# A change to a kernel

A Trainium2 kernel in raw Bass. Each change is traced through the code before it is run; then its result is given, and at the end why.

## The inputs

From the reference program:

~~~python
D_MODEL = 1024
BATCH = 1
SEQ = 512
DEPTH = 2
DEC_BATCH = 8
DEC_SEQ = 8
PAST_LEN = 2048
PAGE_SIZE = 128
N_EVEN = (DEPTH + 1) // 2
N_ODD = DEPTH // 2
ALPHA = (2 * DEPTH) ** 0.25
BETA = (8 * DEPTH) ** -0.25
LN_EPS = 1e-5
RMS_EPS = 1e-6
F32 = jnp.float32
A_WIDTH = D_MODEL // 2
POOL_WINDOWS = (2, 4, 8, 16)
A_GROUPS = len(POOL_WINDOWS)
A_GROUP_DIM = A_WIDTH // A_GROUPS
POOL_BUF = max(POOL_WINDOWS) - 1
B_WIDTH = D_MODEL // 2
B_HEADS = 4
B_HEAD_DIM = B_WIDTH // B_HEADS
CHUNK = 128
EVEN_IN = A_WIDTH + 2 * B_WIDTH
C_WIDTH = D_MODEL // 2
C_HEAD_DIM = 64
C_HEADS = C_WIDTH // C_HEAD_DIM
C_DECAY_LORA = 64
C_ICLR_LORA = 64
C_GATE_LORA = 128
C_COLS = 3 * C_WIDTH + C_DECAY_LORA + C_ICLR_LORA + C_GATE_LORA
RWKV_GN_EPS = 64e-5
D_HEADS = 8
D_NOPE = 64
D_ROPE = 32
D_VDIM = 64
Q_LORA = 256
KV_LORA = 128
D_WIDTH = D_HEADS * D_VDIM
D_COLS = Q_LORA + KV_LORA + D_ROPE
ODD_IN = C_COLS + D_COLS
MLA_SCALE = (D_NOPE + D_ROPE) ** -0.5
ROPE_BASE = 10000.0
~~~

The reference program's inputs, by name, type and shape:

~~~text
x_prompt: float32 [1, 512, 1024]
x_sample: float32 [8, 8, 1024]
state_pool_buf: float32 [1, 8, 15, 512]
state_rwkv: float32 [1, 8, 8, 64, 64]
state_shift: float32 [1, 8, 1, 1792]
cache_ckv: float32 [1, 160, 128, 128]
cache_kpe: float32 [1, 160, 128, 32]
page_table: int32 [8, 16]
ln_g: float32 [2, 2, 1024]
ln_b: float32 [2, 2, 1024]
w_in_even: float32 [1, 1024, 1536]
pool_w: float32 [1, 4, 128, 128]
pool_scale: float32 [1, 512]
sgu_ln_g: float32 [1, 512]
sgu_ln_b: float32 [1, 512]
sgu_w: float32 [1, 4, 128, 128]
sgu_b: float32 [1, 4, 128]
w_out_even: float32 [1, 1024, 1024]
w_in_odd: float32 [1, 1024, 2208]
rwkv_mu: float32 [1, 1792]
rwkv_w0: float32 [1, 512]
rwkv_w2: float32 [1, 64, 512]
rwkv_a0: float32 [1, 512]
rwkv_a2: float32 [1, 64, 512]
rwkv_g2: float32 [1, 128, 512]
rwkv_kk: float32 [1, 512]
rwkv_ka: float32 [1, 512]
rwkv_rk: float32 [1, 512]
rwkv_gn_g: float32 [1, 512]
rwkv_gn_b: float32 [1, 512]
mla_gq: float32 [1, 256]
mla_gkv: float32 [1, 128]
mla_wuq: float32 [1, 256, 768]
mla_wuk: float32 [1, 8, 128, 64]
mla_wuv: float32 [1, 8, 128, 64]
w_out_odd: float32 [1, 1024, 1024]
w_router: float32 [1024, 16]
router_bias: float32 [16]
w_gate: float32 [2, 16, 1024, 256]
w_up: float32 [2, 16, 1024, 256]
w_down: float32 [2, 16, 256, 1024]
~~~

## The kernel

This version passes the check below. Parts that the changes do not touch are left out, as marked.

~~~python
from contextlib import ExitStack
import numpy as np
import concourse.bass as bass
from concourse import mybir
ALU = mybir.AluOpType
ACT = mybir.ActivationFunctionType
AX = mybir.AxisListType
F32 = mybir.dt.float32
P = 128
D_MODEL = 1024
KC = D_MODEL // P
SEQ = 512
# ... lines 13 to 16 left out
NT = len(ROWS)
# ... lines 18 to 40 left out
DECAY = float(np.exp(-0.5))
# ... lines 42 to 47 left out
def constant_table():
# ... lines 49 to 97 left out
    put("iota", np.tile(np.arange(N_EXP) - float(N_EXP), (P, 1)))
# ... lines 99 to 113 left out
LAYERS = 2
# ... lines 115 to 127 left out
    before = lambda *names: [(name, t - 1, 0) for name in names] if t > 0 else []
    after = lambda *names: halves(t + 1, *names)
# ... lines 130 to 137 left out
    before = lambda *names: [(name, t - 1, 0) for name in names]
# ... lines 139 to 191 left out
for layer in range(LAYERS):
# ... lines 193 to 255 left out
for layer in range(LAYERS):
# ... lines 257 to 375 left out
def program(nc, A, outs):
    ctx = ExitStack()
    with ctx:
# ... lines 379 to 432 left out
        ln_affine = sem("ln_affine")
        ln_scaled = sem("ln_scaled")
# ... lines 435 to 452 left out
        scattered = [sem(f"scattered{k}") for k in range(LAYERS)]
# ... lines 454 to 458 left out
        gathered = [[sem(f"gathered{k}{i}") for i in range(NT)] for k in range(LAYERS)]
# ... lines 460 to 540 left out
            def step(ins):
                count[0] += 1
                ins.then_inc(s, 1)
                eng.wait_ge(s, count[0])
# ... lines 545 to 591 left out
        s1 = view(work, o, NT)
# ... lines 593 to 734 left out
        oS = small[:, 4 * NS + P:4 * NS + 2 * P]
        peak = view(stat, 350, 8)
        rsum = view(stat, 358, 4)
        rinv = view(stat, 362, 4)
        off = view(stat, 366, 1)
        max5 = view(stat, 368, 4, 5)
        sum5 = view(stat, 388, 5)
        rinvS = view(stat, 394, 1)
        peakS = view(stat, 396, 1)
        ofpair = lambda n: bank(n, 2, NH, DEC_T)
        table = ctx.enter_context(nc.sbuf_tensor("table", [1, DEC_B * NPG], mybir.dt.int32))
        by_batch = nc.dram_tensor("by_batch", [DEC_B, P, 2, KEYS_W], F32).ap()
        def tok(tile):
            return slice(P * tile, P * tile + ROWS[tile])
        def store(eng, dst, src):
            n_stores[0] += 1
            eng.dma_start(dst, src).then_inc(stored, 16)
        block = ctx.enter_context(nc.Block())
        @block.sync
        def _(sp):
            def load(n, last_job):
                if last_job is not None:
                    take(sp, last_job)
                if BLOCKS[n][0][0] != "scratch":
                    sp.dma_start(slot(n, SLOT), A["stream"][ROW_AT[n]]).then_inc(slot_loaded[n % NSLOT], 16)
            def load_spare(layer, j):
                sp.dma_start(sparse_slot(layer, j, SLOT), A["stream"][ROW_AT[FIRST_EXPERT_BLOCK[layer] + j]])\
                    .then_inc(spare_loaded[layer][j % NSPARSE], 16)
            def load_xT(tile):
                sp.dma_start(xT[:, :, tok(tile)], A["xT"][:, KC * P * tile:KC * P * tile + KC * ROWS[tile]]
                             .rearrange("p (c t) -> p c t", c=KC)).then_inc(xT_loaded[tile], 16)
            load_xT(0)
            n = 0
            while n < len(BLOCKS):
                key = BLOCKS[n][0]
                if n == 2:
                    for tile in range(1, NT):
                        load_xT(tile)
                if n == 3:
                    sp.dma_start(const[:, :], A["const"]).then_inc(const_loaded, 16)
                if n == 5:
                    sp.dma_start(x_t[:, :], A["x"]).then_inc(x_loaded, 16)
                if key == ("scratch", 0):
                    sp.wait_ge(table_loaded, 16)
                    for b in range(DEC_B):
                        for i in range(NPG):
                            page = sp.value_load(table[0:1, b * NPG + i:b * NPG + i + 1], min_val=0,
                                                 max_val=A["pages"].shape[0] - 1)
                            sp.dma_start(by_batch[b, :, :, P * i:P * i + P],
                                         A["pages"][bass.ds(page, 1), :, :].rearrange("o p (w n) -> (o p) w n", w=2))\
                                .then_inc(batch_gathered[b], 16)
                            g, at = i // 4, NPG * P + P * (i % 4)
                            sp.dma_start(by_batch[b, D_ROPE * g:D_ROPE * g + D_ROPE, 0, at:at + P],
                                         A["pages_kpe"][bass.ds(page, 1), :, :].rearrange("o r n -> (o r) n"))\
                                .then_inc(batch_gathered[b], 16)
                if key[0] in ("w_gu", "w_down") and n - NSLOT >= FIRST_EXPERT_BLOCK[key[1]]:
                    layer = key[1]
                    rest = range(n, FIRST_EXPERT_BLOCK[layer] + 3 * N_EXP)
                    take(sp, job(f"{layer}.p{NT - 1}"))
                    for j in (NSLOT, NSLOT + 1):
                        load_spare(layer, j)
                    flag = is_crowded(sp, layer)
                    with sp.If(flag > 0):
                        for m in rest:
                            load(m, BLOCKS[m - NSLOT][1])
                    with sp.Else():
                        sp.wait_ge(scattered[layer], 32 * NT)
                        for i in range(2):
                            sp.wait_ge(xg_loaded[layer][i], 16)
                        for j in range(NSLOT + 2, 3 * N_EXP):
                            if j >= NSPARSE:
                                take(sp, ejob(layer, (j - NSPARSE) // 3, "D1" if (j - NSPARSE) % 3 == 2 else "GU"))
                            load_spare(layer, j)
                        first = job(f"{layer}.e0")
                        used = len(SPARSE_ORDER)
                        landed(sp, first + used - NBANK, NBANK)
                        for b in range(NBANK):
                            skipped = sum(1 for m in range(first + used, first + DENSE - 2 * NT) if m % NBANK == b)
                            sp.sem_inc(filled[b], skipped)
                            sp.sem_inc(emptied[b], skipped)
                        at = FIRST_EXPERT_BLOCK[layer]
                        for i in range(NSLOT):
                            sp.sem_inc(slot_loaded[i], 16 * sum(1 for j in range(NSLOT, 3 * N_EXP) if (at + j) % NSLOT == i))
                    n = rest.stop
                    continue
                load(n, BLOCKS[n - NSLOT][1] if n >= NSLOT else None)
                n += 1
        @block.gpsimd
        def _(pool):
            def ln_params(k):
                pool.dma_start(lnp[:, :], A["ln"][k].partition_broadcast(P)).then_inc(ln_loaded, 16)
            def pool_mixture(layer):
                pool.wait_ge(rows_cleared, 16)
                pool.wait_ge(early_rows, layer + 1)
                for tile in range(NT):
                    if tile == BATCHES[1][0]:
                        pool.wait_ge(rows_ready, layer + 1)
                    r = ROWS[tile]
                    for k in range(2):
                        pool.indirect_dma_start(
                            out=xrows, out_offset=bass.IndirectOffsetOnAxis(ap=rowi[0:r, 2 * tile + k:2 * tile + k + 1], axis=0),
                            in_=x[0:r, tile, :], in_offset=None).then_inc(scattered[layer], 16)
                flag = is_crowded(pool, layer)
                with pool.If(flag > 0):
                    pool.nop()
                with pool.Else():
                    for e in range(LAST_E):
                        landed(pool, ejob(layer, e, "D0"), 2)
                        pool.dma_start(yrows[P * e:P * e + P, :], yS[:, e % NYS, :]).then_inc(y_stored[layer][e % NYS], 16)
                    for i in range(NYS):
                        pool.wait_ge(y_stored[layer][i], 16 * ((LAST_E - 1 - i) // NYS + 1))
                    pool.wait_ge(last_cleared, 16)
                    for tile in range(NT):
                        r = ROWS[tile]
                        for k in range(2):
                            pool.indirect_dma_start(
                                out=yg[tile][k][0:r], out_offset=None, in_=yrows,
                                in_offset=bass.IndirectOffsetOnAxis(ap=rowi[0:r, 2 * tile + k:2 * tile + k + 1], axis=0))\
                                .then_inc(gathered[layer][tile], 16)
            def recurrence():
                pool.wait_ge(scaled_ready, 2 * NT)
                for tile in range(NT):
                    r = ROWS[tile]
                    d = of_tile[tile % 2]
                    for half in range(2):
                        one = c("ident64", r).unsqueeze(1).broadcast_to([r, 4, HD])
                        landed(pool, rec("bA", tile, half), 1)
                        pool.tensor_tensor(d["XA"][0:r, half], one, d["Nd"][0:r, half], ALU.subtract).then_inc(x0_ready, 1)
                    take(pool, rec("kA", tile, 1))
                    for a in (beta, kappa):
                        if tile < SAMPLE:
                            at = a[:, :, tok(tile)].rearrange("p j (c t) -> p j c t", c=2)
                            by = dec[:, :, 2 * tile:2 * tile + 2].unsqueeze(3).broadcast_to([P, 4, 2, CH])
                        else:
                            at = a[:, :, tok(tile)].rearrange("p j (b t) -> p j b t", b=DEC_B)
                            by = decS.unsqueeze(3).broadcast_to([P, 4, DEC_B, DEC_T])
                        pool.tensor_tensor(at, at, by, ALU.mult).then_inc(decayed, 1)
                    if tile < SAMPLE:
                        if tile > 0:
                            landed(pool, rec("EQ", tile - 1, 0), 2)
                        one = c("ident64").unsqueeze(1).unsqueeze(1).broadcast_to([P, 4, 2, HD])
                        by = dec[:, :, 2 * tile:2 * tile + 2].unsqueeze(3).broadcast_to([P, 4, 2, HD])
                        pool.tensor_tensor(diag, one, by, ALU.mult).then_inc(diag_ready, 1)
                    else:
                        for name in ("M", "kA"):
                            landed(pool, rec(name, LAST, 0), 2)
                        for name in ("tokV", "tokA"):
                            landed(pool, rec(name, LAST), 1)
                        pool.dma_start(xs[:, ML_AT:ML_AT + 7, 0:512], A["mla"].rearrange("p (k n) -> p k n", k=7))\
                            .then_inc(mla_loaded, 16)
                        take(pool, rec("pT", tile))
                        by = decS.unsqueeze(3).broadcast_to([P, 4, DEC_B, HD])
                        pool.tensor_tensor(stateS, stateS, by, ALU.mult).then_inc(state_decayed, 1)
            def load_keys(b):
                pool.wait_ge(batch_gathered[b], 32 * NPG)
                if b >= NPGB:
                    take(pool, job(f"Sb{(b - NPGB) // 2}", 3))
                pool.dma_start(pages_at[b % NPGB][:, 0:KEYS_W], by_batch[b, :, 0, :]).then_inc(keys_loaded[b % NPGB], 16)
            def load_values(b):
                if b >= NPGB:
                    take(pool, job(f"Ob{(b - NPGB) // 2}"))
                pool.dma_start(pages_at[b % NPGB][:, KEYS_W:KEYS_W + NPG * P], by_batch[b, :, 1, 0:NPG * P])\
                    .then_inc(values_loaded[b % NPGB], 16)
            def place_queries(pair):
                if pair >= 2:
                    take(pool, job(f"S{4 * pair - 5}", 1))
# ... lines 901 to 1557 left out
                            for s, b in enumerate((2 * at, 2 * at + 1)):
                                i = pe.matmul(bank(n + g)[rows[s], :], qpeS[of, b].rearrange("p h t -> p (h t)"),
                                              kr[b % NPGB][of, :], start=False, stop=True, tile_position=(32 * g, HD * s))
                            done(i, n + g)
                elif name == "Tb":
                    before = job(f"Sb{at}")
                    landed(pe, before, 4)
                    for g in range(5):
                        claim(pe, n + g)
                        for k in range(4 if g < 4 else 0):
                            i = pe.transpose(bank(n + g, 4, P)[:, k, :], sS[:, g, P * k:P * k + P], ident)
                        if g == 4:
                            i = pe.transpose(bank(n + g)[0:NS, 0:P], sOwn, ident)
                        done(i, n + g)
                elif name == "Ob":
                    landed(pe, job(f"Tb{at}"), 5)
                    for b in (2 * at, 2 * at + 1):
                        pe.wait_ge(values_loaded[b % NPGB], 16 * (b // NPGB + 1))
                    claim(pe, n)
                    for k in range(NPG):
                        for s, b in enumerate((2 * at, 2 * at + 1)):
                            pe.matmul(bank(n)[rows[s], 0:P], pTs[:, k, rows[s]], kv[b % NPGB][:, k, :],
                                      start=(k == 0), stop=False)
                    for s in range(2):
                        i = pe.matmul(bank(n)[rows[s], 0:P], pTo[0:NS, rows[s]], ckv[0:NS, NT - 1, :], start=False, stop=True)
                    done(i, n)
                elif name == "oT":
                    landed(pe, job(f"Ob{at}"), 1)
                    claim(pe, n)
                    done(pe.transpose(bank(n)[:, 0:P], oS, ident), n)
                elif name == "1.o":
                    for u in range(N_UNIT if at == 0 else 0):
                        landed(pe, job(f"O{u}"), 1)
                    half_output(1, 0, at)
                elif name == "1.p":
                    half_output(1, 1, at)
                elif name == "ydS":
                    for k in range(DEC_B // 2):
                        landed(pe, job(f"oT{k}"), 1)
                    claim(pe, n)
                    for h in range(NH):
                        i = pe.matmul(bank(n)[rows[h % 2], NS * (h // 2):NS * (h // 2) + NS], wuv[:, HD * h:HD * h + HD],
                                      oTs[:, h].rearrange("p b t -> p (b t)"), start=True, stop=True)
                    done(i, n)
                else:
                    assert False, name
            if LAYERS > 1:
                odd()
                mixture(1)
        @block.scalar
        def _(act):
            step = stepper(act, act_step)
            def copy_xT(name, tile):
                for g in range(2):
                    n = job(name, g)
                    take(act, n)
                    give(act.copy(xT[:, 4 * g:4 * g + 4, tok(tile)], bank(n, 4, P)[:, :, 0:ROWS[tile]]), n)
            def norm(k, tile):
                i, r = NT * k + tile, ROWS[tile]
                act.wait_ge(ln_var, i + 1)
                act.activation(rstd[0:r, tile:tile + 1], rstd[0:r, tile:tile + 1], ACT.Sqrt).then_inc(ln_std, 1)
                act.wait_ge(ln_affine, i + 1)
                act.activation(x[0:r, tile, :], acc[0:r, tile, :], ACT.Identity, bias=nmr[0:r, tile:tile + 1],
                               scale=rstd[0:r, tile:tile + 1]).then_inc(ln_scaled, 1)
            def router_scores(layer, batch):
                a, b = BATCHES[batch]
                act.wait_ge(logits_ready, 2 * layer + batch + 1)
                act.activation(score[:, a:b, :], logit[:, a:b, :], ACT.Sigmoid).then_inc(scores_ready, 1)
            def mixture(layer):
                L = f"{layer}."
                for tile in range(NT):
                    if (layer, tile) != (1, 0):
                        norm(2 * layer, tile)
                    if tile == 3:
                        router_scores(layer, 0)
                    copy_xT(f"{L}mT{tile}", tile)
                router_scores(layer, 1)
                act.wait_ge(ln_done, (2 * layer + 1) * NT)
                for tile in range(NT):
                    r = ROWS[tile]
                    act.activation(acc[0:r, tile, :], x[0:r, tile, :], ACT.Copy, scale=ALPHA).then_inc(acc_scaled, 1)
                flag = is_crowded(act, layer)
                with act.If(flag > 0):
                    for e in range(N_EXP):
                        for m in range(2):
                            for s, (a, nn) in enumerate(SPLITS):
                                n = job(f"{L}e{e}", 4 * m + 2 * s)
                                take(act, n)
                                give(act.activation(hg[:, e % 2, m, a:a + nn], bank(n)[:, 0:nn], ACT.Silu), n)
                with act.Else():
                    def load_rows(e):
                        act.dma_start(xg[:, e % NXG, :], xrows[P * e:P * e + P, :]).then_inc(xg_loaded[layer][e % NXG], 16)
                    def copy_output(e):
                        if e >= NYS:
                            act.wait_ge(y_stored[layer][e % NYS], 16 * (e // NYS))
                        for half in range(2 if e == LAST_E else 1):
                            n = ejob(layer, e, f"D{half}")
                            take(act, n)
                            give(act.copy(yS[:, e % NYS, 512 * half:512 * half + 512], bank(n)), n)
                    act.wait_ge(scattered[layer], 32 * NT)
                    for e in range(NXG):
                        load_rows(e)
                    for e in range(-1, N_EXP + 1):
                        if e + 1 < N_EXP:
                            n = ejob(layer, e + 1, "T0")
                            take(act, n)
                            give(act.copy(xgT[:, (e + 1) % 2, 0:4, :], bank(n, 4, P)), n)
                        if e == 1:
                            n = ejob(layer, LAST_E, "G0")
                            take(act, n)
                            give(act.copy(work[:, 4 * D_MODEL:4 * D_MODEL + 4 * P], bank(n)), n)
                        if e > 0:
                            n = ejob(layer, e - 1, "HT")
                            take(act, n)
                            give(act.copy(hTS[:, (e - 1) % 2, :, :], bank(n, 2, P)), n)
                        if e == LAST_E:
                            copy_output(e - 1)
                        if 0 <= e < N_EXP:
                            n = ejob(layer, e, "GU")
                            take(act, n)
                            if e > 0:
                                landed(act, ejob(layer, e - 1, "GU"), 1)
                            act.activation(hgS, bank(n)[:, 0:D_EXP], ACT.Silu).then_inc(silu_done[layer], 1)
                            if e + NXG < N_EXP:
                                take(act, ejob(layer, e, "T1"))
                                load_rows(e + NXG)
                        if e > 0 and e != LAST_E:
                            copy_output(e - 1)
            def gate(m):
                for s, (a, nn) in enumerate(HALVES):
                    n = au_job(m, s)
                    take(act, n)
                    give(act.activation(uT[:, m - 4, a:a + nn], bank(n)[:, 0:nn], ACT.Gelu), n)
            def pool_group(g):
                for s, (a, nn) in enumerate(SPLITS):
                    n = job(f"pool{g}", s)
                    take(act, n)
                    give(act.activation(cat[:, g, a:a + nn], bank(n)[:, 0:nn], ACT.Copy, scale=pscale[:, g:g + 1]), n)
            for tile in range(NT):
                n = job("v", tile)
                take(act, n)
                give(act.activation(vn[0:ROWS[tile], tile, :], bank(n)[0:ROWS[tile], :], ACT.Gelu), n)
            act.wait_ge(vn_var, 1)
            act.activation(vrstd, vrstd, ACT.Sqrt).then_inc(vn_std, 1)
            gate(4)
            act.wait_ge(even_loaded, 16)
            for g in range(HB - 1):
                gate(5 + g)
                pool_group(g)
            pool_group(HB - 1)
            mixture(0)
            def latent_rows(tile):
                r = ROWS[tile]
                n = job(f"dtok{tile}")
                take(act, n)
                give(act.copy(pd[0:r, tile, :], bank(n)[0:r, 0:D_COLS]), n)
            def odd():
                norm(1, 0)
                for tile in range(NT):
                    if tile + 1 < NT:
                        norm(1, tile + 1)
                    copy_xT(f"xT{tile}", tile)
                    if tile > 0:
                        latent_rows(tile - 1)
                latent_rows(NT - 1)
                for name, at in PREPARE:
# ... lines 1724 to 1892 left out
        def _(dve):
# ... lines 1894 to 1932 left out
                affine(k, tile)
            def first_of(out, key, top, a, b, width):
                nt = b - a
                step(dve.tensor_reduce(top, key, AX.X, ALU.max))
                step(dve.tensor_tensor(out, key, top.unsqueeze(2).broadcast_to([P, nt, width]), ALU.is_equal))
                iota = c("iota")[:, 0:width].unsqueeze(1).broadcast_to([P, nt, width])
                step(dve.tensor_tensor(out, out, iota, ALU.mult))
                step(dve.tensor_reduce(top, out, AX.X, ALU.min))
                step(dve.tensor_tensor(out, iota, top.unsqueeze(2).broadcast_to([P, nt, width]), ALU.is_equal))
            def copy_logits(layer, tile):
                r = ROWS[tile]
                n = job(f"{layer}.rt{tile}")
                take(dve, n)
                give(dve.tensor_copy(logit[0:r, tile, :], bank(n)[0:r, 0:N_EXP]), n)
                if tile + 1 in (b for _, b in BATCHES):
                    landed(dve, n, 1)
                    step(dve.memset(s2[:, 0:1], 0.0))
                    dve.memset(s2[:, 0:1], 0.0).then_inc(logits_ready, 1)
            def route(layer, batch):
                a, b = BATCHES[batch]
                nt = b - a
                of = lambda v: v[:, a:b]
                wide = lambda v: v.unsqueeze(3).broadcast_to([P, nt, NG, EPG])
                v4 = lambda v: v[:, a:b].rearrange("p t (g e) -> p t g e", g=NG)
                dve.wait_ge(scores_ready, 2 * layer + batch + 1)
                if batch == 0:
                    dve.wait_ge(router_loaded, 32)
                step(dve.tensor_tensor(of(biased), of(score), rbias.unsqueeze(1).broadcast_to([P, nt, N_EXP]), ALU.add))
                pair = of(biased).rearrange("p t (q e) -> p t q e", e=2)
                hi = of(t0)[:, :, 0:2 * NG]
                both_of = of(t1)[:, :, 0:2 * NG]
                dve.tensor_tensor(hi, pair[:, :, :, 0], pair[:, :, :, 1], ALU.max)
                step(dve.tensor_tensor(both_of, pair[:, :, :, 0], pair[:, :, :, 1], ALU.add))
                hi2 = hi.rearrange("p t (g q) -> p t g q", q=2)
                sum2 = both_of.rearrange("p t (g q) -> p t g q", q=2)
                dve.tensor_tensor(of(gs), hi2[:, :, :, 0], hi2[:, :, :, 1], ALU.add)
                step(dve.tensor_tensor(of(gt), sum2[:, :, :, 0], sum2[:, :, :, 1], ALU.max))
                step(dve.tensor_tensor(of(gs), of(gs), of(gt), ALU.max))
                first_of(of(gm), of(gs), s1[:, a:b], a, b, NG)
                step(dve.tensor_scalar(of(gt), of(gm), 2 * BIG, -BIG, ALU.mult, ALU.add))
                step(dve.tensor_tensor(v4(t0), v4(biased), wide(of(gt)), ALU.min))
                first_of(of(sel), of(t0), s1[:, a:b], a, b, N_EXP)
                step(dve.scalar_tensor_tensor(of(t0), of(sel), -2 * BIG, of(t0), ALU.mult, ALU.add))
                first_of(of(t1), of(t0), s1[:, a:b], a, b, N_EXP)
                dve.tensor_tensor(of(both), of(sel), of(t1), ALU.add).then_inc(sel_ready, 1)
                dve.wait_ge(sel_ready, 2 * layer + batch + 1)
                if batch == 0:
                    dve.tensor_copy(earlier[:, 1, :], both[:, 0, :])
                    dve.tensor_tensor(earlier[:, 2, :], both[:, 0, :], both[:, 1, :], ALU.add).then_inc(counted, 1)
                else:
                    dve.tensor_tensor(earlier[:, 1, :], earlier[:, 0, :], both[:, 3, :], ALU.add)
                    dve.tensor_tensor(earlier[NS:P, 2, :], earlier[NS:P, 0, :], both[NS:P, 3, :], ALU.add)
                    step(dve.tensor_tensor(earlier[0:NS, 2, :], earlier[0:NS, 0, :], both[0:NS, 3, :], ALU.add))
                    dve.tensor_tensor(earlier[0:NS, 2, :], earlier[0:NS, 2, :], both[0:NS, 4, :], ALU.add).then_inc(counted, 1)
                step(dve.tensor_tensor(of(gates), of(both), of(score), ALU.mult))
                step(dve.tensor_reduce(s2[:, a:b], of(gates), AX.X, ALU.add))
                step(dve.reciprocal(s2[:, a:b], s2[:, a:b]))
                step(dve.tensor_tensor(of(gates), of(gates), s2[:, a:b].unsqueeze(2).broadcast_to([P, nt, N_EXP]), ALU.mult))
            def assign(layer, batch):
                a, b = BATCHES[batch]
                nt = b - a
                of = lambda v: v[:, a:b]
                n = job(f"{layer}.pos{batch}")
                take(dve, n)
                pos = bank(n, 3, N_EXP)
                base = c("rowbase")
                if batch == 0:
                    give(dve.tensor_tensor(of(t0), pos, base.unsqueeze(1).broadcast_to([P, nt, N_EXP]), ALU.add), n)
                else:
                    dve.tensor_tensor(t0[:, 3], pos[:, 0], base, ALU.add)
                    dve.tensor_tensor(t0[0:NS, 4], pos[0:NS, 1], base[0:NS], ALU.add)
                    give(dve.tensor_reduce(s1[:, 0:1], pos[:, 2], AX.X, ALU.max), n)
                landed(dve, n, 1)
                for k, one in enumerate((sel, t1)):
                    dve.tensor_tensor(of(biased), of(one), of(t0), ALU.mult)
                    step(dve.tensor_tensor(of(one), of(one), of(gates), ALU.mult))
                    dve.tensor_reduce(row[:, a:b, k], of(biased), AX.X, ALU.add)
                    step(dve.tensor_reduce(gate2[:, a:b, k], of(one), AX.X, ALU.add))
                i = dve.tensor_copy(rowi[:, 2 * a:2 * b], row[:, a:b].rearrange("p t k -> p (t k)"))
                if batch == 0:
# ... lines 2013 to 2019 stand in the diff
                dve.memset(nobody, 0.0)
                dve.memset(earlier[:, 0, :], 0.0)
                step(dve.memset(logit[:, NT - 1, :], 0.0))
                norm_output(layer, 0)
                norm_output(layer, 1)
                copy_logits(layer, 0)
                norm_output(layer, 2)
                copy_logits(layer, 1)
                norm_output(layer, 3)
                copy_logits(layer, 2)
                route(layer, 0)
                norm_output(layer, 4)
                copy_logits(layer, 3)
                assign(layer, 0)
                copy_logits(layer, 4)
                route(layer, 1)
                assign(layer, 1)
                dve.wait_ge(acc_scaled, NT * (layer + 1))
                flag = is_crowded(dve, layer)
                steps_before = step.count[0]
                with dve.If(flag > 0):
                    for e in range(N_EXP):
                        for m in range(2):
                            for s, (a, nn) in enumerate(SPLITS):
                                n = job(f"{L}e{e}", 4 * m + 2 * s)
                                landed(dve, n, 1)
                                take(dve, n + 1)
                                give(dve.tensor_tensor(hT[:, e % 2, m, a:a + nn], hg[:, e % 2, m, a:a + nn],
                                                       bank(n + 1)[:, 0:nn], ALU.mult), n + 1)
                        for half in range(2):
                            for tile in range(NT):
                                r = ROWS[tile]
                                n = job(f"{L}e{e}", 8 + NT * half + tile)
                                take(dve, n)
                                cols = slice(512 * half, 512 * half + 512)
                                give(dve.scalar_tensor_tensor(acc[0:r, tile, cols], bank(n)[0:r, :], gates[0:r, tile, e:e + 1],
                                                              acc[0:r, tile, cols], ALU.mult, ALU.add), n)
                    landed_all(dve, f"{L}e{N_EXP - 1}")
                    for tile in range(NT):
                        row_stats(2 * layer + 1, tile)
                        scale_rows(2 * layer + 1, tile)
                        affine(2 * layer + 1, tile)
                steps_after = step.count[0]
                step.count[0] = steps_before
                with dve.Else():
                    def copy_output(e):
                        n = ejob(layer, e, "D1")
                        if e >= NYS:
                            dve.wait_ge(y_stored[layer][e % NYS], 16 * (e // NYS))
                        take(dve, n)
                        give(dve.tensor_copy(yS[:, e % NYS, 512:], bank(n)), n)
                    for tile in range(NT):
                        r = ROWS[tile]
                        i = dve.tensor_scalar(gate_at[tile][0:r], c("lastslots", r), t0[0:r, tile, LAST_E:], gates[0:r, tile, LAST_E:],
                                              ALU.is_equal, ALU.mult)
                    i.then_inc(last_gates, 1)
                    for e in range(-1, N_EXP):
                        if e + 1 < N_EXP:
                            n = ejob(layer, e + 1, "T1")
                            take(dve, n)
                            give(dve.tensor_copy(xgT[:, (e + 1) % 2, 4:8, :], bank(n, 4, P)), n)
                        if e == 1:
                            n = ejob(layer, LAST_E, "G1")
                            take(dve, n)
                            give(dve.tensor_copy(gate_by[NT - 1], bank(n)[:, 0:NS]), n)
                        if e == LAST_E:
                            copy_output(e - 1)
                        if e >= 0:
                            n = ejob(layer, e, "GU")
                            dve.wait_ge(silu_done[layer], e + 1)
                            give(dve.tensor_tensor(hS[:, e % 2, :], hgS, bank(n)[:, D_EXP:], ALU.mult), n)
                        if 0 < e < LAST_E:
                            copy_output(e - 1)
                    def add_row(tile, k):
                        r = ROWS[tile]
                        if k == 0:
                            dve.wait_ge(gathered[layer][tile], 32)
                        dve.scalar_tensor_tensor(acc[0:r, tile, :], yg[tile][k][0:r], gate2[0:r, tile, k:k + 1],
                                                 acc[0:r, tile, :], ALU.mult, ALU.add).then_inc(combined[layer], 1)
                        dve.wait_ge(combined[layer], 2 * tile + k + 1)
# ... lines 2100 to 2552 left out
~~~

## The check

Each version is built for the chip and then run in the instruction-level simulator with its race detector on. The run must end, and the outputs must be finite and agree with the reference within bounds. A version can fail by a data race, a semaphore race, a deadlock, NaN or inf, wrong values, a read of memory that it has not written, or a refusal by the build. The simulator fills memory that was never written with NaN and refuses most reads of bytes that still belong to an earlier tile. The race detector takes semaphore waits and drains, with what follows from them, as order. Queue order serves between TensorE's matmuls and transposes, except in the row-tile case below; on another engine it does not order a compute instruction's write after an earlier compute instruction's read, whatever the distance. It also counts as data races, when nothing orders them, two engines on one PSUM bank and 32-partition quadrant, reads included; two matmuls from different row tiles of one tiling mode into one bank and quadrant; and two Pool instructions in which different Q7 cores both read or both write the same 16 partitions, the cores being counted from each operand's start partition. A wait on an engine's compute instruction covers its earlier compute instructions. Most reads of SBUF or PSUM bytes last written under another tensor's name are refused, padding included.

## Change 1, to the kernel above

~~~diff
--- before.py
+++ after.py
@@ -2013,7 +2013,7 @@
                     i.then_inc(early_rows, 1)
                     step(dve.tensor_tensor(earlier[:, 0, :], earlier[:, 2, :], both[:, 2, :], ALU.add))
                 else:
-                    step(dve.tensor_scalar(s1[:, 0:1], s1[:, 0:1], float(P), None, ALU.is_gt))
+                    step(dve.tensor_scalar(s1[:, 0:1], s1[:, 0:1], 10.0, None, ALU.is_gt))
                     dve.tensor_copy(crowded[0:1, 0:1], s1[0:1, 0:1]).then_inc(rows_ready, 1)
             def mixture(layer):
                 L = f"{layer}."
~~~

### Trace

1. The diff has one hunk, in `assign`, batch 1. The scalar of `step(dve.tensor_scalar(s1[:, 0:1], s1[:, 0:1], float(P), None, ALU.is_gt))` goes from 128.0 to 10.0. It touches `s1[:, 0:1]` and, through the next line, `crowded[0:1, 0:1]` and `rows_ready`. No shape, bank, slot or semaphore line changes.

2. Is the operand legal? It is an immediate in the same instruction on the same SBUF column; a VectorE immediate is fp32 and 10.0 is exact. The in-place compare sits inside `step`, so the copy to `crowded` follows a completed write.

3. What value does the flag take? `s1[:, 0:1]` is `tensor_reduce(... pos[:, 2] ..., ALU.max)`, used as the largest per-expert load and formerly compared with the 128 rows of `xrows[P * e:P * e + P, :]`. The inputs give 512 + 8·8 = 576 tokens, and `for k in range(2)` gives two experts each, so 1152 assignments. A maximum of 10 or less would need at least 116 experts. `N_EXP` is left out, but `logit` rows share one bank with `pos` as `bank(n, 3, N_EXP)`, and a bank has 512 fp32 columns, so `N_EXP` ≤ 170. That alone does not settle it, yet `3 * N_EXP` weight blocks per layer and the fully unrolled loops suggest far fewer. The flag is taken as 1 in both layers.

4. Do the engines agree on the branch? SP, Pool, ACT and DVE each call `is_crowded(eng, layer)` and test `flag > 0`. PE's branch is left out. One flag drives all of them, so no split follows from the constant.

5. Does the dense arithmetic hold? For each expert, ACT writes `hg`, DVE forms `hT`, and 2·NT = 10 jobs add `gates[..., e:e+1]` times a bank into `acc`. With 8 + 10 = 18 jobs per expert, an `acc` half is touched again 18 jobs later, with `take` and `give` between. `hg[:, e % 2]` is rewritten two experts on, behind the bank chain. Nonselected gates are zero through `both`, so the values equal the top-2 mixture without a capacity limit. No wrong value emerges.

6. Do the counts match? The DVE saves `steps_before` and resets `step.count[0]` before Else. SP's `sem_inc` compensation is in Else only: the sparse path is padded up to the dense counts. Dense needs no padding, and no deadlock is visible.

7. Which waits go away when Else is skipped? Among them `act.wait_ge(scattered[layer], 32 * NT)`, `sp.wait_ge(scattered[layer], 32 * NT)`, the `xg_loaded` waits, the `y_stored` waits and DVE's `gathered` wait. Yet Pool issues the scatters before the flag: per tile two `indirect_dma_start(out=xrows, ..., in_=x[0:r, tile, :])`, ten in all, reaching 16·10 = 160 = 32·5. In the dense branch Pool executes only `pool.nop()`.

8. Who then orders those reads of `x`? After `mixture(0)` ACT enters `odd()` and runs `norm(1, 0)`, which writes `x[0:r, 0, :]` after waiting only on `ln_var` and `ln_affine`. These come from DVE's `row_stats` and `scale_rows`, placed after `landed_all(dve, ...)`, a chain through PE, ACT, DVE and weight loads. None of these printed lines waits on `scattered[0]`. The Trainium skill says that a DMA's data movement is known complete only by its full semaphore count. The read of `x` by the scatter and ACT's write are unordered, however long the dense loop takes.

9. Is the same gap found elsewhere? `rowi` is read by the layer 0 scatters and rewritten by `tensor_copy(rowi...)` in layer 1; layer 1's scatters write `xrows` again. In Else the ACT wait on 160 led these orders. Also `load_spare` for j = NSLOT and NSLOT+1 is issued before the flag, with no printed dense wait on `spare_loaded`; the slots' addresses are left out.

10. Could an omitted line close it? `is_crowded`, `affine` and the later Pool flow are not printed. The explicit `scattered` waits stand only in the two Else branches, which points to the dense branch lacking them.

11. Weighing: deadlock and wrong values find no support. The unordered pair of scatter read of `x` and `norm(1, 0)` write comes first and does not depend on timing under a detector that requires waits. A data race is the forecast, with doubt left by the unseen lines.

Verdict before the run: it fails with a data race (chance of passing: 33 in 100).

### Result

The version failed with a data race.

~~~text
RaceCondition: Single-core race (core 0)
WRITE(x) without proper synchronization with prior op READ(x) that updates scattered0 to 32, but this WRITE only waited on scattered0 >= 0. The prior op is SDMA packets on SWDGE queue 0 (qPoolDynamic) engines 0,1,2,3,4,5,6,7,8,9,10,11,12,13,14,15 (#12 on engine 0).
Prior Instruction I-3017 :  PL DMACopy out=[dt.float32@xrows_set:[[1024, 2560], [1, 1024]]] in=[dt.float32@x_set:[[5120, 128], [1, 1024]], dt.int32@rowi_set+1:[[10, 128], [1, 1]], R[Pool_last_index_3015]] queue=qPoolDynamic mode=Copy oob_is_err=True cce_op=AluOpType.bypass single_packet=False ant_dge_precooked=False  update:S[scattered0]+=16
Current Instruction I-13180 : ACT Activation wait:S[ln_affine]>=6 out=[dt.float32@x_set:[[5120, 128], [1, 1024]]] in=[dt.float32@acc_set:[[5120, 128], [1, 1024]], dt.float32@stat_set+88:[[512, 128], [1, 1]], dt.float32@stat_set+80:[[512, 128], [1, 1]], 0] func=ActivationFunctionType.Identity  update:S[ln_scaled]++1
~~~

## Trying a fix

Step 8 found it: I-3017, a `scattered0` scatter, reads `x`; I-13180, `norm(1, 0)` on ACT, rewrites tile 0, waiting on `ln_affine` 6 alone. The dense branch needs the 160 wait at ACT's head, plus step 9's two `spare_loaded` waits, a likely second gap.

~~~diff
--- before.py
+++ after.py
@@ -1639,4 +1639,7 @@
                 flag = is_crowded(act, layer)
                 with act.If(flag > 0):
+                    act.wait_ge(scattered[layer], 32 * NT)
+                    for j in (NSLOT, NSLOT + 1):
+                        act.wait_ge(spare_loaded[layer][j % NSPARSE], 16)
                     for e in range(N_EXP):
                         for m in range(2):
~~~

Ten scatters raise `scattered[layer]` to exactly 160 before Pool's branch, so ACT cannot block there. ACT's later write of `x` follows, and so, through the bank chain, should the layer 1 writes of `rowi` and `xrows`. Each spare semaphore gets one load, hence 16, before SP's branch. The main risk is another ordering that only the sparse branch supplied, such as `last_cleared`, or a left-out dense line that was never run. Chance of passing: 66 in 100.

The patched version passed the check.

The run confirms that the patched version passes the check; it was not run on a chip. The `scattered[layer]` wait cures the fault and keeps the new limit. The two `spare_loaded` waits rest on a guess at left-out lines, were not tested alone, and may order more than needed. ACT's dense loop can no longer overlap the scatters. "`ln_affine` 6 alone" fits the writing instruction only: `norm` also waits on `ln_var`.

## Why change 1 failed

Before an engine rewrites the source of a DMA, something must show that the DMA's read is over; here that is a wait on the full count of `scattered[0]`, on ACT or on an engine that ACT then waits for. The check demands such an order, and the Trainium skill agrees that only the full count shows a DMA to be done. With `float(P)`, ACT's wait in Else protected the pair; the dense branch lacked it already. Whether a chip would suffer is unclear: nothing orders the pair, but the whole dense loop lies between.

The trace in hindsight. One clause of step 3 is false: `logit` rows do not share `bank(n, 3, N_EXP)` with `pos`, since `copy_logits` reads them from other jobs; the bound of 170 stands on `pos = bank(n, 3, N_EXP)` alone. Step 8 decided the case, and step 7 supplied the lost waits and the count 160. Step 3 also guessed at `N_EXP`, left out; the message settles the branch for layer 0, since the sparse one would have waited on `scattered0`. Steps 4 and 10 relied on unseen lines for PE and `is_crowded`; the printed waits proved enough.

Step 9's `rowi` and `xrows` doubts are likely closed in the patched version by ACT's `scattered` wait, through the later chain to DVE and Pool. Its `spare_loaded` doubt is met by waits of its own, but no run showed that they were needed.

To carry over. When a changed threshold sends a run down the other branch, list the semaphore waits that only the old branch held, and look for DMAs issued before the branch whose source is rewritten after it, or whose destination is read or rewritten after it.
